# A change to a kernel

A Trainium2 kernel in Tile. Each change is traced through the code before it is run; then its result is given, and at the end why.

## The inputs

From the reference program:

~~~python
D_MODEL = 1024
BATCH = 1
SEQ = 1024
DEPTH = 2
MIX_WIDTH = D_MODEL
A_WIDTH = MIX_WIDTH // 2
B_WIDTH = MIX_WIDTH - A_WIDTH
A_HEADS = 4
A_V_HEAD = A_WIDTH // A_HEADS
A_QK_HEAD = A_V_HEAD // 2
B_HEAD = 64
B_Q_HEADS = B_WIDTH // B_HEAD
B_KV_HEADS = 2
B_REP = B_Q_HEADS // B_KV_HEADS
GRID_W = 64
ROPE_THETA = 10000.0
NUM_BUCKETS = 32
MAX_DISTANCE = 128
Q_BLOCK = 128
EPS = 1e-6
SPLIT_SIZES = [A_WIDTH, A_WIDTH, A_WIDTH, A_WIDTH,
               B_WIDTH, B_KV_HEADS * B_HEAD, B_KV_HEADS * B_HEAD, B_WIDTH]
IN_COLS = sum(SPLIT_SIZES)
SPLIT_POINTS = [int(v) for v in np.cumsum(SPLIT_SIZES)[:-1]]
kernel_name = "hymba_diffattn_gqa_axialrope_encoder"
_drawn_inputs = setup_inputs
def setup_inputs(seed: int = 0) -> dict:
    key = jax.random.key(seed)
    ks = jax.random.split(key, 10)
    f32 = jnp.float32
    x = jax.random.normal(ks[0], (BATCH, SEQ, D_MODEL), f32)
    rel_bias = 0.5 * jax.random.normal(ks[1], (NUM_BUCKETS, A_HEADS), f32)
    pre_norm_g = 1.0 + 0.05 * jax.random.normal(ks[2], (DEPTH, D_MODEL), f32)
    w_in = jax.random.normal(ks[3], (DEPTH, D_MODEL, IN_COLS), f32) * D_MODEL ** -0.5
    diff_lambda = 0.1 * jax.random.normal(ks[4], (DEPTH, 4, A_QK_HEAD), f32)
    diff_subln_g = 1.0 + 0.05 * jax.random.normal(ks[5], (DEPTH, A_V_HEAD), f32)
    q_norm_g = 1.0 + 0.05 * jax.random.normal(ks[6], (DEPTH, B_HEAD), f32)
    k_norm_g = 1.0 + 0.05 * jax.random.normal(ks[7], (DEPTH, B_HEAD), f32)
    w_out = jax.random.normal(ks[8], (DEPTH, MIX_WIDTH, D_MODEL), f32) * MIX_WIDTH ** -0.5
    post_norm_g = 1.0 + 0.05 * jax.random.normal(ks[9], (DEPTH, D_MODEL), f32)
    return {"x": x, "rel_bias": rel_bias, "pre_norm_g": pre_norm_g, "w_in": w_in,
            "diff_lambda": diff_lambda, "diff_subln_g": diff_subln_g,
            "q_norm_g": q_norm_g, "k_norm_g": k_norm_g, "w_out": w_out,
            "post_norm_g": post_norm_g}
def setup_inputs(seed=0):
    import zlib
    import numpy as np
    out = dict(_drawn_inputs(seed))
    spreads = {}
    factors = {'q_norm_g': 8.0, 'k_norm_g': 8.0}
    for name, (base, spread) in spreads.items():
        noise = np.random.default_rng([zlib.crc32(name.encode()), seed]).standard_normal(out[name].shape)
        drawn = base * np.exp(spread * noise) if base else spread * noise
        out[name] = __import__('jax').numpy.asarray(drawn.astype(out[name].dtype))
    for name, factor in factors.items():
        out[name] = (out[name] * factor).astype(out[name].dtype)
    return out
~~~

## The kernel

This version passes the check below.

~~~python
import math
from contextlib import ExitStack
import concourse.bass as bass
import concourse.tile as tile
from concourse import mybir
from concourse.masks import make_identity
from concourse._compat import with_exitstack
F32 = mybir.dt.float32
F32R = mybir.dt.float32r
AF = mybir.ActivationFunctionType
ALU = mybir.AluOpType
AX = mybir.AxisListType
PSUM = bass.MemoryType.PSUM
DRAM = bass.MemoryType.DRAM
P = 128
S = 1024
D = 1024
NT = 8
NK = 8
DEPTH = 2
EPS = 1e-6
AD = 3
BD = 2
CP = 1024
C_AQ, C_AK, C_AV, C_AG, C_BQ, C_BK, C_BG = 0, 512, 1024, 1536, 2048, 2560, 2816
@with_exitstack
def hybrid_encoder(ctx, tc, x, rel_bias, pre_norm_g, w_in, diff_lambda, diff_subln_g,
                   q_norm_g, k_norm_g, w_out, post_norm_g, onehot, rope, out):
    nc = tc.nc
    def pool(name, **kw):
        return ctx.enter_context(tc.tile_pool(name=name, **kw))
    cst = pool("cst", bufs=1)
    sb = pool("sb", bufs=1)
    sm = pool("sm", bufs=1)
    ps = pool("ps", bufs=1, space=PSUM)
    dr = pool("dr", bufs=1, space=DRAM)
    uid = [0]
    def nm(p):
        uid[0] += 1
        return f"{p}{uid[0]}"
    def h_tile(shape, dt=F32):
        return sb.tile(shape, dt, tag="h", name=nm("h"), bufs=10)
    def w_tile(shape, dt=F32R):
        return sb.tile(shape, dt, tag="w", name=nm("w"), bufs=8)
    def e_tile(shape=(P, 1024), dt=F32):
        return sb.tile(list(shape), dt, tag="e", name=nm("e"), bufs=6)
    def y_tile():
        return sb.tile([P, D], F32, tag="y", name=nm("y"), bufs=8)
    def o_tile(shape=(P, 512)):
        return sb.tile(list(shape), F32, tag="o", name=nm("o"), bufs=2)
    def s_tile(n=1, tag="s", bufs=12):
        return sm.tile([P, n], F32, tag=f"{tag}{n}", name=nm("s"), bufs=bufs)
    def ps_s(shape=(P, 1024), dt=F32):
        return ps.tile(list(shape), dt, tag="S", name=nm("pS"), bufs=2)
    def ps_t(shape=(P, 512), dt=F32):
        return ps.tile(list(shape), dt, tag="T", name=nm("pT"), bufs=2)
    def ps_o():
        return ps.tile([P, 512], F32, tag="O", name=nm("pO"), bufs=2)
    def d_tile(shape, name):
        return dr.tile(shape, F32, tag=name, name=name)
    def f(t):
        return t.bitcast(F32)
    def bcast_row(row, n):
        return row.broadcast_to([P, n])
    ident = cst.tile([P, P], F32, tag="ident", name="ident")
    make_identity(nc, ident)
    identr = cst.tile([P, P], F32R, tag="identr", name="identr")
    nc.vector.tensor_copy(identr, ident)
    mhalf = cst.tile([P, 16], F32, tag="mhalf", name="mhalf")
    nc.gpsimd.memset(mhalf, -0.5)
    x1_d = d_tile([S, D], "x1_d")
    def rpow(dst, src, scale, eps):
        n = src.shape[-1]
        nc.vector.tensor_scalar(dst, src, scale, eps, ALU.mult, ALU.add)
        nc.gpsimd.tensor_tensor(dst, dst, mhalf[:, :n], ALU.pow)
    def split(hi, lo, src):
        nc.scalar.copy(hi, src)
        nc.vector.tensor_tensor(lo, src, f(hi), ALU.subtract)
    def new_h(th):
        return [[h_tile([P, 4, 512], F32R) for _ in range(2)] for _ in range(2)]
    def prenorm_a(xt, g, ht, junk):
        ss = s_tile()
        nc.scalar.activation(junk, xt, AF.Square, accum_out=ss)
        rs = s_tile()
        rpow(rs, ss, 1.0 / D, EPS)
        nc.vector.scalar_tensor_tensor(ht, xt, rs, g, ALU.mult, ALU.mult)
    def prenorm_b(t, ht, hT):
        c0 = (t % 4) * P
        for kh in range(2):
            pT = ps_t((P, 4, P))
            for i in range(4):
                k = kh * 4 + i
                nc.tensor.transpose(pT[:, i, :], ht[:, k * P:(k + 1) * P], ident)
            split(hT[0][kh][:, :, c0:c0 + P], hT[1][kh][:, :, c0:c0 + P], pT)
    def load_w(src, c0, n=512):
        his, los = [], []
        for kh in range(2):
            raw = h_tile([P, 4, n])
            hi = w_tile([P, 4, n])
            lo = w_tile([P, 4, n])
            for q in range(2):
                r0 = (kh * 4 + q * 2) * P
                sl = slice(q * 2, q * 2 + 2)
                nc.sync.dma_start(raw[:, sl, :],
                                  src[r0:r0 + 2 * P, c0:c0 + n].rearrange("(k p) c -> p k c", p=P))
                nc.scalar.copy(hi[:, sl, :], raw[:, sl, :])
                nc.gpsimd.tensor_tensor(lo[:, sl, :], raw[:, sl, :], f(hi[:, sl, :]), ALU.subtract)
            his.append(hi)
            los.append(lo)
        return his, los
    def mm_tok(dst, hT, t, w, n=512):
        h, c0 = hT[t // 4], (t % 4) * P
        whi, wlo = w
        for k in range(NK):
            a, b = k // 4, k % 4
            xh = h[0][a][:, b, c0:c0 + P]
            xl = h[1][a][:, b, c0:c0 + P]
            nc.tensor.matmul(dst, xh, whi[a][:, b, :n], start=(k == 0), stop=False)
            nc.tensor.matmul(dst, xh, wlo[a][:, b, :n], start=False, stop=False)
            nc.tensor.matmul(dst, xl, whi[a][:, b, :n], start=False, stop=(k == NK - 1))
    def mm_col(dst, h, w, cb):
        whi, wlo = w
        cs = slice(cb * P, cb * P + P)
        for k in range(NK):
            a, b = k // 4, k % 4
            nc.tensor.matmul(dst, whi[a][:, b, cs], h[0][a][:, b, :], start=(k == 0), stop=False)
            nc.tensor.matmul(dst, whi[a][:, b, cs], h[1][a][:, b, :], start=False, stop=False)
            nc.tensor.matmul(dst, wlo[a][:, b, cs], h[0][a][:, b, :], start=False, stop=(k == NK - 1))
    rep_d = d_tile([4, P, 2048], "rep_d")
    def build_bias_rows():
        rbT = s_tile(4, "rbT", 1)
        nc.sync.dma_start(rbT[:32], rel_bias)
        line_d = d_tile([4, 2048], "line_d")
        for j in range(2):
            oh = e_tile()
            nc.sync.dma_start(oh[:32], onehot[:, j * 1024:j * 1024 + 1024])
            pl = ps_s()
            for i in range(2):
                c = i * 512
                nc.tensor.matmul(pl[:4, c:c + 512], rbT[:32], oh[:32, c:c + 512], start=True, stop=True)
            lt = e_tile()
            nc.vector.tensor_scalar(lt[:4], pl[:4], -1.0, None, ALU.mult)
            nc.sync.dma_start(line_d[:, j * 1024:j * 1024 + 1024], lt[:4])
        for h in range(4):
            nc.sync.dma_start(rep_d[h], line_d[h:h + 1, :].broadcast_to([P, 2048]))
    def layer(l, hT):
        last = l == DEPTH - 1
        lam_init = 0.8 - 0.6 * math.exp(-0.3 * l)
        wl = w_in[l]
        aq_d = d_tile([4, 2, P, S], f"aq_d{l}")
        ak_d = d_tile([4, 2, P, S], f"ak_d{l}")
        av_d = d_tile([4, P, 2, NT, P], f"av_d{l}")
        bq_d = d_tile([P, 8, S], f"bq_d{l}")
        bk_d = d_tile([P, 2, 2, S], f"bk_d{l}")
        bv_d = d_tile([P, 2, NT, P], f"bv_d{l}")
        gsub = cst.tile([P, P], F32, tag="gsub", name=f"gsub{l}")
        neglam = cst.tile([P, 1], F32, tag="neglam", name=f"neglam{l}")
        tabs = h_tile([P, 4, NT, 64])
        def prep():
            dl = o_tile((P, 4, 64))
            nc.sync.dma_start(dl, diff_lambda[l:l + 1].broadcast_to([P, 4, 64]))
            lp = s_tile(2, "lp", 1)
            junk = o_tile((P, 64))
            for j in range(2):
                nc.vector.tensor_tensor(junk, dl[:, 2 * j, :], dl[:, 2 * j + 1, :], ALU.mult)
                nc.vector.tensor_reduce(out=lp[:, j:j + 1], in_=junk, axis=AX.X, op=ALU.add)
            nc.scalar.activation(lp, lp, AF.Exp)
            nc.vector.tensor_tensor(neglam, lp[:, 1:2], lp[:, 0:1], ALU.subtract)
            nc.vector.tensor_scalar(neglam, neglam, 1.0, -lam_init, ALU.mult, ALU.add)
            nc.sync.dma_start(gsub, bcast_row(diff_subln_g[l:l + 1, :], P))
            nc.vector.tensor_scalar(gsub, gsub, 1.0 - lam_init, None, ALU.mult)
            cs_t = e_tile((P, 2, NT, 64))
            nc.sync.dma_start(cs_t, rope)
            for j, gsrc in enumerate((q_norm_g, k_norm_g)):
                g = cst.tile([P, 64], F32, tag="ng", name=nm("ng"))
                gs = cst.tile([P, 64], F32, tag="ngs", name=nm("ngs"))
                nc.sync.dma_start(g, bcast_row(gsrc[l:l + 1, :], 64))
                g2 = g.rearrange("p (i two) -> p i two", two=2)
                gs2 = gs.rearrange("p (i two) -> p i two", two=2)
                nc.vector.tensor_copy(gs2[:, :, 0:1], g2[:, :, 1:2])
                nc.vector.tensor_copy(gs2[:, :, 1:2], g2[:, :, 0:1])
                for i, gg in ((0, g), (1, gs)):
                    nc.vector.tensor_tensor(tabs[:, 2 * j + i], cs_t[:, i],
                                            gg.rearrange("p (o c) -> p o c", o=1).broadcast_to([P, NT, 64]),
                                            ALU.mult)
        ys = [None] * NT
        def gate_post(t, gi, src):
            if ys[t] is None:
                ys[t] = y_tile()
            dst = ys[t][:, gi * 512:gi * 512 + 512]
            nc.scalar.activation(dst, src, AF.Silu)
            if gi == 0:
                d4 = dst.rearrange("p (h c) -> p h c", c=P)
                g4 = gsub.rearrange("p (o c) -> p o c", o=1).broadcast_to([P, 4, P])
                nc.vector.tensor_tensor(d4, d4, g4, ALU.mult)
        def rope_norm(src, t, nh, tab, eps, scale, dst):
            sq = e_tile((P, nh, 64))
            nc.scalar.activation(sq, src, AF.Square)
            ms = s_tile(nh, "ms", 3)
            nc.vector.tensor_reduce(out=ms, in_=sq, axis=AX.X, op=ALU.add)
            ta = tabs[:, tab, t:t + 1, :].broadcast_to([P, nh, 64])
            tb = tabs[:, tab + 1, t:t + 1, :].broadcast_to([P, nh, 64])
            nc.vector.tensor_tensor(dst, src, ta, ALU.mult)
            s4 = src.rearrange("p h (i two) -> p h i two", two=2)
            q4 = sq.rearrange("p h (i two) -> p h i two", two=2)
            b4 = tb.rearrange("p h (i two) -> p h i two", two=2)
            for a in range(2):
                nc.vector.tensor_tensor(q4[:, :, :, a], s4[:, :, :, 1 - a], b4[:, :, :, a], ALU.mult)
            nc.vector.tensor_tensor(dst, dst, sq, ALU.add)
            rpow(ms, ms, scale, eps)
            nc.vector.tensor_tensor(dst, dst, ms.rearrange("p (h o) -> p h o", o=1).broadcast_to([P, nh, 64]),
                                    ALU.mult)
        def bkv_post(t, src):
            kv = src.rearrange("p (h c) -> p h c", c=64)
            kk = e_tile((P, 2, 64))
            rope_norm(kv[:, 0:2], t, 2, 2, EPS, 1.0 / 64, kk)
            st = e_tile((P, 4, 2, 2, 64), F32R)
            for dup in range(2):
                nc.scalar.copy(st[:, 0:2, 0, dup, :], kk)
            for dup in range(2):
                nc.vector.tensor_tensor(st[:, 0:2, 1, dup, :], kk, f(st[:, 0:2, 0, 0, :]), ALU.subtract)
            sv = e_tile((P, 2, 2, 64), F32R)
            split(sv[:, :, 0, :], sv[:, :, 1, :], kv[:, 2:4])
            nc.sync.dma_start(bv_d[:, :, t, :], f(sv).rearrange("p h a c -> p h (a c)"))
            def later():
                pk = ps_t((P, 4, P), F32R)
                for hh in range(2):
                    for hl in range(2):
                        nc.tensor.transpose(pk[:, hh * 2 + hl, :],
                                            st[:, hh, hl].rearrange("p a c -> p (a c)"), identr)
                sk = e_tile((P, 4, P), F32R)
                nc.scalar.copy(sk, f(pk))
                nc.sync.dma_start(bk_d[:, :, :, t * P:(t + 1) * P].rearrange("p a b c -> p (a b) c"), f(sk))
            return later
        def bq_post(t, src):
            qq = e_tile((P, 8, 64))
            rope_norm(src.rearrange("p (h c) -> p h c", c=64), t, 8, 0, 64 * EPS, 1.0, qq)
            st = e_tile((P, 8, 2, 64), F32R)
            nc.scalar.copy(st[:, :, 0, :], qq)
            nc.gpsimd.tensor_tensor(st[:, :, 1, :], qq, f(st[:, :, 0, :]), ALU.subtract)
            def later():
                sq_ = e_tile((P, 8, P), F32R)
                for hh in range(2):
                    pq = ps_t((P, 4, P), F32R)
                    for i in range(4):
                        nc.tensor.transpose(pq[:, i, :], st[:, hh * 4 + i].rearrange("p a c -> p (a c)"), identr)
                    nc.scalar.copy(sq_[:, hh * 4:hh * 4 + 4, :], f(pq))
                nc.sync.dma_start(bq_d[:, :, t * P:(t + 1) * P], f(sq_))
            return later
        def av_post(t, src):
            sv = e_tile((P, 2, 512), F32R)
            split(sv[:, 0, :], sv[:, 1, :], src)
            for hl in range(2):
                nc.sync.dma_start(av_d[:, :, hl, t, :].rearrange("h p c -> p h c"),
                                  f(sv)[:, hl, :].rearrange("p (h c) -> p h c", c=P))
        queue = []
        def tok_chunk(w, post, n=512):
            per = 1024 // n
            for tp in range(NT // per):
                pt = ps_s((P, per, n))
                for j in range(per):
                    t = tp * per + j
                    mm_tok(pt[:, j, :], hT, t, w, n)
                    while len(queue) > 1:
                        queue.pop(0)()
                    more = post(t, pt[:, j, :])
                    if more:
                        queue.append(more)
        def col_chunk(w, dst_d, scale):
            for cb in range(4):
                pt = ps_s()
                for th in range(2):
                    mm_col(pt[:, th * 512:th * 512 + 512], hT[th], w, cb)
                    while queue:
                        queue.pop(0)()
                hi = e_tile(dt=F32R)
                lo = e_tile(dt=F32R)
                nc.scalar.activation(hi, pt, AF.Copy, scale=scale)
                nc.vector.scalar_tensor_tensor(lo, pt, scale, f(hi), ALU.mult, ALU.subtract)
                nc.sync.dma_start(dst_d[cb, 0], f(hi))
                nc.sync.dma_start(dst_d[cb, 1], f(lo))
        w0 = load_w(wl, C_AG)
        prep()
        tok_chunk(w0, lambda t, s: gate_post(t, 0, s))
        tok_chunk(load_w(wl, C_BK, 256), bkv_post, 256)
        if l == 0:
            build_bias_rows()
        tok_chunk(load_w(wl, C_BQ), bq_post)
        col_chunk(load_w(wl, C_AQ), aq_d, -0.125)
        col_chunk(load_w(wl, C_AK), ak_d, 1.0)
        tok_chunk(load_w(wl, C_AV), av_post)
        tok_chunk(load_w(wl, C_BG), lambda t, s: gate_post(t, 1, s))
        av_parts = []
        trans = []
        def step(unit, depth=1):
            more = unit()
            ready = bool(av_parts)
            while len(trans) >= depth:
                trans.pop(0)()
            if ready:
                av_parts.pop(0)()
            trans.append(more)
        def parts_after(parts):
            prev = trans.pop()
            def run():
                prev()
                av_parts.extend(parts)
            trans.append(run)
        def flush():
            while trans or av_parts:
                if trans:
                    trans.pop(0)()
                if av_parts:
                    av_parts.pop(0)()
        def transpose_probs(e, aT, qi):
            c0 = qi * P
            for kh in range(2):
                pT = ps_t((P, 4, P))
                for i in range(4):
                    k = kh * 4 + i
                    nc.tensor.transpose(pT[:, i, :], e[:, k * P:(k + 1) * P], ident)
                split(aT[0][kh][:, :, c0:c0 + P], aT[1][kh][:, :, c0:c0 + P], pT)
        def new_probs():
            return [[w_tile([P, 4, 512]) for _ in range(2)] for _ in range(2)]
        def load_a(h):
            Q = h_tile([P, 2, S], F32R)
            KH = h_tile([P, 2, S], F32R)
            KL = h_tile([P, 2, S], F32R)
            T5 = h_tile([P, 1920])
            V = h_tile([P, 2, NT, P], F32R)
            for half in range(2):
                rows = slice(half * 64, half * 64 + 64)
                nc.sync.dma_start(f(Q)[rows], aq_d[h, half].rearrange("(c p) t -> p c t", p=64))
                nc.sync.dma_start(f(KH)[rows], ak_d[h, 0].rearrange("(c p) t -> p c t", p=64))
                nc.sync.dma_start(f(KL)[rows], ak_d[h, 1].rearrange("(c p) t -> p c t", p=64))
            rows_h = rep_d[h]
            nc.sync.dma_start(T5, bass.AP(tensor=rows_h.tensor, offset=rows_h.offset + 127,
                                          ap=[[2047, P], [1, 1920]]))
            nc.sync.dma_start(f(V), av_d[h])
            return Q, KH, KL, V, T5
        def a_unit(data, t, qi, aT, r0):
            Q, KH, KL, V, T5 = data
            bias = T5[:, 896 - P * t:896 - P * t + 1024]
            es = []
            sums = s_tile(2, "asum", 4)
            for c in range(2):
                pS = ps_s()
                q = Q[:, c, t * P:(t + 1) * P]
                for kh in range(2):
                    n = slice(kh * 512, kh * 512 + 512)
                    nc.tensor.matmul(pS[:, n], q, KH[:, c, n], start=True, stop=False)
                    nc.tensor.matmul(pS[:, n], q, KL[:, c, n], start=False, stop=True)
                e = e_tile()
                m = s_tile()
                nc.vector.tensor_tensor_reduce(out=e, in0=pS, in1=bias, op0=ALU.add, op1=ALU.min,
                                               scale=1.0, scalar=3.0e38, accum_out=m)
                nc.scalar.activation(e, e, AF.Exp, bias=m, scale=-1.0, accum_out=sums[:, c:c + 1])
                es.append(e)
            rec = s_tile(2, "arec", 4)
            nc.vector.reciprocal(rec, sums)
            cc = s_tile()
            nc.gpsimd.tensor_tensor(cc, sums[:, 0:1], rec[:, 1:2], ALU.mult)
            nc.gpsimd.tensor_tensor(cc, cc, neglam, ALU.mult)
            nc.vector.tensor_copy(r0[:, qi:qi + 1], rec[:, 0:1])
            if CP:
                a, b = es[0][:, :CP], es[1][:, :CP]
                nc.gpsimd.tensor_scalar(b, b, cc, 0.0, ALU.mult, ALU.add)
                nc.gpsimd.tensor_tensor(a, a, b, ALU.add)
            if CP < S:
                a, b = es[0][:, CP:], es[1][:, CP:]
                nc.vector.scalar_tensor_tensor(a, b, cc, a, ALU.mult, ALU.add)
            return lambda: transpose_probs(es[0], aT, qi)
        def a_out(h, g, data, aT, r0):
            V = data[3]
            pO = ps_o()
            def part(i):
                for k in (2 * i, 2 * i + 1):
                    a, b = k // 4, k % 4
                    nc.tensor.matmul(pO, V[:, 0, k, :], aT[0][a][:, b, :], start=(k == 0), stop=False)
                    nc.tensor.matmul(pO, V[:, 0, k, :], aT[1][a][:, b, :], start=False, stop=False)
                    nc.tensor.matmul(pO, V[:, 1, k, :], aT[0][a][:, b, :], start=False, stop=(k == NK - 1))
                if i == 3:
                    finish()
            def finish():
                oT = o_tile()
                nc.scalar.copy(oT, pO)
                pT = ps_o()
                p4 = pT.rearrange("p (q c) -> p q c", c=P)
                for qi in range(4):
                    nc.tensor.transpose(p4[:, qi, :], oT[:, qi * P:(qi + 1) * P], ident)
                oq = o_tile((P, P))
                ms = s_tile(4, "oms", 3)
                for qi in range(4):
                    nc.scalar.activation(oq, p4[:, qi, :], AF.Square, accum_out=ms[:, qi:qi + 1])
                fr = s_tile(4, "ofr", 3)
                nc.gpsimd.tensor_tensor(fr, r0, r0, ALU.mult)
                nc.gpsimd.tensor_tensor(ms, ms, fr, ALU.mult)
                nc.gpsimd.tensor_scalar(ms, ms, 1.0 / P, EPS, ALU.mult, ALU.add)
                nc.gpsimd.tensor_tensor(ms, ms, mhalf[:, :4], ALU.pow)
                nc.gpsimd.tensor_tensor(fr, ms, r0, ALU.mult)
                for qi in range(4):
                    yv = ys[g * 4 + qi][:, h * P:(h + 1) * P]
                    nc.vector.scalar_tensor_tensor(yv, p4[:, qi, :], fr[:, qi:qi + 1], yv, ALU.mult, ALU.mult)
            return [lambda i=i: part(i) for i in range(4)]
        for h in range(4):
            data = load_a(h)
            for g in range(2):
                aT = new_probs()
                r0 = s_tile(4, "r0", 3)
                for qi in range(4):
                    step(lambda: a_unit(data, g * 4 + qi, qi, aT, r0), AD)
                parts_after(a_out(h, g, data, aT, r0))
        BV = h_tile([P, 2, NT, P], F32R)
        nc.sync.dma_start(f(BV), bv_d)
        def b_unit(Q, K, j, t, qi, aT, sr):
            pS = ps_s()
            q = Q[:, j, t * P:(t + 1) * P]
            for kh in range(2):
                n = slice(kh * 512, kh * 512 + 512)
                nc.tensor.matmul(pS[:, n], q, K[:, 0, n], start=True, stop=False)
                nc.tensor.matmul(pS[:, n], q, K[:, 1, n], start=False, stop=True)
            m = s_tile()
            nc.vector.tensor_reduce(out=m, in_=pS, axis=AX.X, op=ALU.max, negate=True)
            e = e_tile()
            nc.scalar.activation(e, pS, AF.Exp, bias=m, scale=1.0, accum_out=sr[:, j * 4 + qi:j * 4 + qi + 1])
            return lambda: transpose_probs(e, aT, qi)
        def b_out(hp, g, j, aT, oT, sr):
            kv = hp // 2
            pO = ps_o()
            def part(i):
                for k in (2 * i, 2 * i + 1):
                    a, b = k // 4, k % 4
                    nc.tensor.matmul(pO, BV[:, kv, k, :], aT[0][a][:, b, :], start=(k == 0), stop=False)
                    nc.tensor.matmul(pO, BV[:, kv, k, :], aT[1][a][:, b, :], start=False, stop=(k == NK - 1))
                if i == 3:
                    finish()
            def finish():
                mine = slice(j * 64, j * 64 + 64)
                other = slice(64 - j * 64, 128 - j * 64)
                nc.scalar.copy(oT[mine], pO[other])
                nc.vector.tensor_tensor(oT[mine], oT[mine], pO[mine], ALU.add)
                if j == 0:
                    return
                nc.vector.reciprocal(sr, sr)
                pT = ps_o()
                p4 = pT.rearrange("p (q c) -> p q c", c=P)
                for qi in range(4):
                    nc.tensor.transpose(p4[:, qi, :], oT[:, qi * P:(qi + 1) * P], ident)
                for qi in range(4):
                    for jj in range(2):
                        c0 = 512 + hp * P + jj * 64
                        yv = ys[g * 4 + qi][:, c0:c0 + 64]
                        nc.vector.scalar_tensor_tensor(yv, p4[:, qi, jj * 64:jj * 64 + 64],
                                                       sr[:, jj * 4 + qi:jj * 4 + qi + 1], yv, ALU.mult, ALU.mult)
            return [lambda i=i: part(i) for i in range(4)]
        for kv in range(2):
            K = h_tile([P, 2, S], F32R)
            nc.sync.dma_start(f(K), bk_d[:, kv])
            for pr in range(2):
                hp = kv * 2 + pr
                Q = h_tile([P, 2, S], F32R)
                nc.sync.dma_start(f(Q), bq_d[:, hp * 2:hp * 2 + 2, :])
                for g in range(2):
                    oT = o_tile()
                    sr = s_tile(8, "sr", 3)
                    for j in range(2):
                        aT = new_probs()
                        for qi in range(4):
                            step(lambda: b_unit(Q, K, j, g * 4 + qi, qi, aT, sr), BD)
                        parts_after(b_out(hp, g, j, aT, oT, sr))
        flush()
        gp = h_tile([P, 2, D])
        nc.sync.dma_start(gp[:, 0, :], bcast_row(post_norm_g[l:l + 1, :], D))
        if not last:
            nc.sync.dma_start(gp[:, 1, :], bcast_row(pre_norm_g[l + 1:l + 2, :], D))
        def mm_out(dst, yT, w):
            whi, wlo = w
            for k in range(NK):
                a, b = k // 4, k % 4
                nc.tensor.matmul(dst, yT[:, 0, k, :], whi[a][:, b, :], start=(k == 0), stop=False)
                nc.tensor.matmul(dst, yT[:, 0, k, :], wlo[a][:, b, :], start=False, stop=False)
                nc.tensor.matmul(dst, yT[:, 1, k, :], whi[a][:, b, :], start=False, stop=(k == NK - 1))
        def y_transposed(t):
            yT = h_tile([P, 2, NK, P], F32R)
            for kh in range(2):
                pT = ps_t((P, 4, P))
                for i in range(4):
                    k = kh * 4 + i
                    nc.tensor.transpose(pT[:, i, :], ys[t][:, k * P:(k + 1) * P], ident)
                split(yT[:, 0, kh * 4:kh * 4 + 4, :], yT[:, 1, kh * 4:kh * 4 + 4, :], pT)
            return yT
        yTs = [y_transposed(0)]
        yn = [None] * NT
        ss = [[None] * NT for _ in range(2)]
        def out_half(nh, t, pY):
            if nh == 0:
                yn[t] = y_tile()
            j = o_tile()
            ss[nh][t] = s_tile(1, "oss", 12)
            nc.scalar.activation(j, pY, AF.Square, accum_out=ss[nh][t])
            nc.scalar.copy(yn[t][:, nh * 512:nh * 512 + 512], pY)
        def finish(t):
            rows = slice(t * P, (t + 1) * P)
            xt = e_tile()
            nc.sync.dma_start(xt, x[0, rows, :] if l == 0 else x1_d[rows, :])
            rs = s_tile()
            nc.vector.tensor_tensor(rs, ss[0][t], ss[1][t], ALU.add)
            rpow(rs, rs, 1.0 / D, EPS)
            nc.vector.scalar_tensor_tensor(yn[t], yn[t], rs, gp[:, 0, :], ALU.mult, ALU.mult)
            nc.vector.tensor_tensor(yn[t], yn[t], xt, ALU.add)
            if last:
                nc.sync.dma_start(out[0, rows, :], yn[t])
            else:
                nc.sync.dma_start(x1_d[rows, :], yn[t])
                prenorm_a(yn[t], gp[:, 1, :], yn[t], xt)
        w = load_w(w_out[l], 0)
        for t in range(NT):
            pY = ps_o()
            mm_out(pY, yTs[t], w)
            if t + 1 < NT:
                yTs.append(y_transposed(t + 1))
            out_half(0, t, pY)
        w = load_w(w_out[l], 512)
        hN = []
        for t in range(NT):
            pY = ps_o()
            mm_out(pY, yTs[t], w)
            out_half(1, t, pY)
            finish(t)
            if not last and t % 4 == 3:
                hN.append(new_h(t // 4))
                for u in range(t - 3, t + 1):
                    prenorm_b(u, yn[u], hN[-1])
        return hN
    g0 = h_tile([P, D])
    nc.sync.dma_start(g0, bcast_row(pre_norm_g[0:1, :], D))
    hT = [new_h(0), new_h(1)]
    for t in range(NT):
        xt = e_tile()
        nc.sync.dma_start(xt, x[0, t * P:(t + 1) * P, :])
        ht = e_tile()
        prenorm_a(xt, g0, ht, ht)
        prenorm_b(t, ht, hT[t // 4])
    for l in range(DEPTH):
        hT = layer(l, hT)
def _constants():
    import numpy as np
    rel = np.arange(2047) - 1023
    n = np.abs(rel)
    large = 8 + (np.log(np.maximum(n, 1).astype(np.float32) / np.float32(8))
                 / np.float32(math.log(16)) * np.float32(8)).astype(np.int32)
    bucket = np.where(rel > 0, 16, 0) + np.where(n < 8, n, np.minimum(large, 15))
    onehot = np.zeros((32, 2048), np.float32)
    onehot[bucket, np.arange(2047)] = 1.0
    inv = np.float32(10000.0) ** (-np.arange(0, 32, 2, dtype=np.float32) / np.float32(32))
    tok = np.arange(S)
    ang = np.concatenate([(tok // 64).astype(np.float32)[:, None] * inv,
                          (tok % 64).astype(np.float32)[:, None] * inv], axis=1)
    cos, sin = np.cos(ang), np.sin(ang)
    c2 = np.repeat(cos, 2, axis=1)
    s2 = np.stack([-sin, sin], axis=-1).reshape(S, 64)
    rope = np.stack([c2, s2]).reshape(2, NT, P, 64).transpose(2, 0, 1, 3)
    return onehot, np.ascontiguousarray(rope.astype(np.float32))
_INS = ['x', 'rel_bias', 'pre_norm_g', 'w_in', 'diff_lambda', 'diff_subln_g', 'q_norm_g', 'k_norm_g',
        'w_out', 'post_norm_g']
_OUTS = [((1, 1024, 1024), 'float32')]
def kernel(**inputs):
    import numpy as _np
    import concourse.bacc as _bacc
    import concourse.tile as _tile
    from concourse import mybir as _mybir
    from concourse.bass_utils import run_bass_kernel_spmd as _run
    nc = _bacc.Bacc("TRN2", target_bir_lowering=False, num_devices=1)
    onehot, rope = _constants()
    named = {name: _np.ascontiguousarray(inputs[name]) for name in _INS}
    named["onehot"] = onehot
    named["rope"] = rope
    arrays, args = {}, []
    for name, a in named.items():
        arrays[f"in_{name}_dram"] = a
        args.append(nc.dram_tensor(f"in_{name}_dram", a.shape, _mybir.dt.from_np(a.dtype), kind="ExternalInput").ap())
    for i, (shape, dtype) in enumerate(_OUTS):
        dt = _mybir.dt.from_np(_np.dtype(dtype))
        args.append(nc.dram_tensor(f"out_{i}_dram", shape, dt, kind="ExternalOutput").ap())
    with _tile.TileContext(nc) as tc:
        hybrid_encoder(tc, *args)
    r = _run(nc, [arrays], core_ids=[0])
    got = tuple(r.results[0][f"out_{i}_dram"] for i in range(len(_OUTS)))
    return got[0]
~~~

## The check

Each version is built for the chip and then run in the instruction-level simulator with its race detector on. The run must end, and the outputs must be finite and agree with the reference within bounds. A version can fail by a data race, a semaphore race, a deadlock, NaN or inf, wrong values, a read of memory that it has not written, or a refusal by the build. The simulator fills memory that was never written with NaN and refuses most reads of bytes that still belong to an earlier tile. Tile gives a tile its slot at its first write; tiles of one tag take their slots in the order in which the code first writes them, while other ready work may be reordered; a deadlock over slots is found when the kernel is built.

## Change 1, to the kernel above

~~~diff
--- before.py
+++ after.py
@@ -22,6 +22,7 @@
 AD = 3
 BD = 2
 CP = 1024
+YD = 2
 C_AQ, C_AK, C_AV, C_AG, C_BQ, C_BK, C_BG = 0, 512, 1024, 1536, 2048, 2560, 2816
 @with_exitstack
 def hybrid_encoder(ctx, tc, x, rel_bias, pre_norm_g, w_in, diff_lambda, diff_subln_g,
@@ -44,8 +45,8 @@
         return sb.tile(shape, dt, tag="w", name=nm("w"), bufs=8)
     def e_tile(shape=(P, 1024), dt=F32):
         return sb.tile(list(shape), dt, tag="e", name=nm("e"), bufs=6)
-    def y_tile():
-        return sb.tile([P, D], F32, tag="y", name=nm("y"), bufs=8)
+    def y_tile(shape=(P, D), dt=F32):
+        return sb.tile(list(shape), dt, tag="y", name=nm("y"), bufs=8)
     def o_tile(shape=(P, 512)):
         return sb.tile(list(shape), F32, tag="o", name=nm("o"), bufs=2)
     def s_tile(n=1, tag="s", bufs=12):
@@ -94,38 +95,36 @@
             split(hT[0][kh][:, :, c0:c0 + P], hT[1][kh][:, :, c0:c0 + P], pT)
     def load_w(src, c0, n=512):
         his, los = [], []
-        for kh in range(2):
-            raw = h_tile([P, 4, n])
-            hi = w_tile([P, 4, n])
-            lo = w_tile([P, 4, n])
+        per = 2048 // n
+        for k0 in range(0, NK, per):
+            raw = h_tile([P, per, n])
+            hi = w_tile([P, per, n])
+            lo = w_tile([P, per, n])
+            step = per // 2
             for q in range(2):
-                r0 = (kh * 4 + q * 2) * P
-                sl = slice(q * 2, q * 2 + 2)
+                r0 = (k0 + q * step) * P
+                sl = slice(q * step, q * step + step)
                 nc.sync.dma_start(raw[:, sl, :],
-                                  src[r0:r0 + 2 * P, c0:c0 + n].rearrange("(k p) c -> p k c", p=P))
+                                  src[r0:r0 + step * P, c0:c0 + n].rearrange("(k p) c -> p k c", p=P))
                 nc.scalar.copy(hi[:, sl, :], raw[:, sl, :])
                 nc.gpsimd.tensor_tensor(lo[:, sl, :], raw[:, sl, :], f(hi[:, sl, :]), ALU.subtract)
-            his.append(hi)
-            los.append(lo)
+            his += [hi[:, i, :] for i in range(per)]
+            los += [lo[:, i, :] for i in range(per)]
         return his, los
-    def mm_tok(dst, hT, t, w, n=512):
+    def mm3(dst, xh, xl, wh, wl, k):
+        nc.tensor.matmul(dst, xh, wh, start=(k == 0), stop=False)
+        nc.tensor.matmul(dst, xh, wl, start=False, stop=False)
+        nc.tensor.matmul(dst, xl, wh, start=False, stop=(k == NK - 1))
+    def mm_tok(dst, hT, t, w):
         h, c0 = hT[t // 4], (t % 4) * P
-        whi, wlo = w
         for k in range(NK):
             a, b = k // 4, k % 4
-            xh = h[0][a][:, b, c0:c0 + P]
-            xl = h[1][a][:, b, c0:c0 + P]
-            nc.tensor.matmul(dst, xh, whi[a][:, b, :n], start=(k == 0), stop=False)
-            nc.tensor.matmul(dst, xh, wlo[a][:, b, :n], start=False, stop=False)
-            nc.tensor.matmul(dst, xl, whi[a][:, b, :n], start=False, stop=(k == NK - 1))
+            mm3(dst, h[0][a][:, b, c0:c0 + P], h[1][a][:, b, c0:c0 + P], w[0][k], w[1][k], k)
     def mm_col(dst, h, w, cb):
-        whi, wlo = w
         cs = slice(cb * P, cb * P + P)
         for k in range(NK):
             a, b = k // 4, k % 4
-            nc.tensor.matmul(dst, whi[a][:, b, cs], h[0][a][:, b, :], start=(k == 0), stop=False)
-            nc.tensor.matmul(dst, whi[a][:, b, cs], h[1][a][:, b, :], start=False, stop=False)
-            nc.tensor.matmul(dst, wlo[a][:, b, cs], h[0][a][:, b, :], start=False, stop=(k == NK - 1))
+            mm3(dst, w[0][k][:, cs], w[1][k][:, cs], h[0][a][:, b, :], h[1][a][:, b, :], k)
     rep_d = d_tile([4, P, 2048], "rep_d")
     def build_bias_rows():
         rbT = s_tile(4, "rbT", 1)
@@ -143,7 +142,41 @@
             nc.sync.dma_start(line_d[:, j * 1024:j * 1024 + 1024], lt[:4])
         for h in range(4):
             nc.sync.dma_start(rep_d[h], line_d[h:h + 1, :].broadcast_to([P, 2048]))
-    def layer(l, hT):
+    def prep(l):
+        lam_init = 0.8 - 0.6 * math.exp(-0.3 * l)
+        gsub = cst.tile([P, P], F32, tag="gsub", name=f"gsub{l}")
+        neglam = cst.tile([P, 1], F32, tag="neglam", name=f"neglam{l}")
+        tabs = h_tile([P, 4, NT, 64])
+        dl = o_tile((P, 4, 64))
+        nc.sync.dma_start(dl, diff_lambda[l:l + 1].broadcast_to([P, 4, 64]))
+        lp = s_tile(2, "lp", 1)
+        junk = o_tile((P, 64))
+        for j in range(2):
+            nc.vector.tensor_tensor(junk, dl[:, 2 * j, :], dl[:, 2 * j + 1, :], ALU.mult)
+            nc.vector.tensor_reduce(out=lp[:, j:j + 1], in_=junk, axis=AX.X, op=ALU.add)
+        nc.scalar.activation(lp, lp, AF.Exp)
+        nc.vector.tensor_tensor(neglam, lp[:, 1:2], lp[:, 0:1], ALU.subtract)
+        nc.vector.tensor_scalar(neglam, neglam, 1.0, -lam_init, ALU.mult, ALU.add)
+        nc.sync.dma_start(gsub, bcast_row(diff_subln_g[l:l + 1, :], P))
+        nc.vector.tensor_scalar(gsub, gsub, 1.0 - lam_init, None, ALU.mult)
+        cs_t = e_tile((P, 2, NT, 64))
+        nc.sync.dma_start(cs_t, rope)
+        for j, gsrc in enumerate((q_norm_g, k_norm_g)):
+            g = cst.tile([P, 64], F32, tag="ng", name=nm("ng"))
+            gs = cst.tile([P, 64], F32, tag="ngs", name=nm("ngs"))
+            nc.sync.dma_start(g, bcast_row(gsrc[l:l + 1, :], 64))
+            g2 = g.rearrange("p (i two) -> p i two", two=2)
+            gs2 = gs.rearrange("p (i two) -> p i two", two=2)
+            nc.vector.tensor_copy(gs2[:, :, 0:1], g2[:, :, 1:2])
+            nc.vector.tensor_copy(gs2[:, :, 1:2], g2[:, :, 0:1])
+            for i, gg in ((0, g), (1, gs)):
+                nc.vector.tensor_tensor(tabs[:, 2 * j + i], cs_t[:, i],
+                                        gg.rearrange("p (o c) -> p o c", o=1).broadcast_to([P, NT, 64]),
+                                        ALU.mult)
+        return tabs, gsub, neglam
+    def first_weights(l):
+        return load_w(w_in[l], C_BK, 256), load_w(w_in[l], C_BQ)
+    def layer(l, hT, w_kv, w_q, tabs, gsub, neglam):
         last = l == DEPTH - 1
         lam_init = 0.8 - 0.6 * math.exp(-0.3 * l)
         wl = w_in[l]
@@ -153,36 +186,6 @@
         bq_d = d_tile([P, 8, S], f"bq_d{l}")
         bk_d = d_tile([P, 2, 2, S], f"bk_d{l}")
         bv_d = d_tile([P, 2, NT, P], f"bv_d{l}")
-        gsub = cst.tile([P, P], F32, tag="gsub", name=f"gsub{l}")
-        neglam = cst.tile([P, 1], F32, tag="neglam", name=f"neglam{l}")
-        tabs = h_tile([P, 4, NT, 64])
-        def prep():
-            dl = o_tile((P, 4, 64))
-            nc.sync.dma_start(dl, diff_lambda[l:l + 1].broadcast_to([P, 4, 64]))
-            lp = s_tile(2, "lp", 1)
-            junk = o_tile((P, 64))
-            for j in range(2):
-                nc.vector.tensor_tensor(junk, dl[:, 2 * j, :], dl[:, 2 * j + 1, :], ALU.mult)
-                nc.vector.tensor_reduce(out=lp[:, j:j + 1], in_=junk, axis=AX.X, op=ALU.add)
-            nc.scalar.activation(lp, lp, AF.Exp)
-            nc.vector.tensor_tensor(neglam, lp[:, 1:2], lp[:, 0:1], ALU.subtract)
-            nc.vector.tensor_scalar(neglam, neglam, 1.0, -lam_init, ALU.mult, ALU.add)
-            nc.sync.dma_start(gsub, bcast_row(diff_subln_g[l:l + 1, :], P))
-            nc.vector.tensor_scalar(gsub, gsub, 1.0 - lam_init, None, ALU.mult)
-            cs_t = e_tile((P, 2, NT, 64))
-            nc.sync.dma_start(cs_t, rope)
-            for j, gsrc in enumerate((q_norm_g, k_norm_g)):
-                g = cst.tile([P, 64], F32, tag="ng", name=nm("ng"))
-                gs = cst.tile([P, 64], F32, tag="ngs", name=nm("ngs"))
-                nc.sync.dma_start(g, bcast_row(gsrc[l:l + 1, :], 64))
-                g2 = g.rearrange("p (i two) -> p i two", two=2)
-                gs2 = gs.rearrange("p (i two) -> p i two", two=2)
-                nc.vector.tensor_copy(gs2[:, :, 0:1], g2[:, :, 1:2])
-                nc.vector.tensor_copy(gs2[:, :, 1:2], g2[:, :, 0:1])
-                for i, gg in ((0, g), (1, gs)):
-                    nc.vector.tensor_tensor(tabs[:, 2 * j + i], cs_t[:, i],
-                                            gg.rearrange("p (o c) -> p o c", o=1).broadcast_to([P, NT, 64]),
-                                            ALU.mult)
         ys = [None] * NT
         def gate_post(t, gi, src):
             if ys[t] is None:
@@ -214,11 +217,11 @@
             kv = src.rearrange("p (h c) -> p h c", c=64)
             kk = e_tile((P, 2, 64))
             rope_norm(kv[:, 0:2], t, 2, 2, EPS, 1.0 / 64, kk)
-            st = e_tile((P, 4, 2, 2, 64), F32R)
+            st = y_tile((P, 2, 2, 2, 64), F32R)
             for dup in range(2):
-                nc.scalar.copy(st[:, 0:2, 0, dup, :], kk)
+                nc.scalar.copy(st[:, :, 0, dup, :], kk)
             for dup in range(2):
-                nc.vector.tensor_tensor(st[:, 0:2, 1, dup, :], kk, f(st[:, 0:2, 0, 0, :]), ALU.subtract)
+                nc.vector.tensor_tensor(st[:, :, 1, dup, :], kk, f(st[:, :, 0, 0, :]), ALU.subtract)
             sv = e_tile((P, 2, 2, 64), F32R)
             split(sv[:, :, 0, :], sv[:, :, 1, :], kv[:, 2:4])
             nc.sync.dma_start(bv_d[:, :, t, :], f(sv).rearrange("p h a c -> p h (a c)"))
@@ -228,18 +231,18 @@
                     for hl in range(2):
                         nc.tensor.transpose(pk[:, hh * 2 + hl, :],
                                             st[:, hh, hl].rearrange("p a c -> p (a c)"), identr)
-                sk = e_tile((P, 4, P), F32R)
+                sk = y_tile((P, 4, P), F32R)
                 nc.scalar.copy(sk, f(pk))
                 nc.sync.dma_start(bk_d[:, :, :, t * P:(t + 1) * P].rearrange("p a b c -> p (a b) c"), f(sk))
             return later
         def bq_post(t, src):
             qq = e_tile((P, 8, 64))
             rope_norm(src.rearrange("p (h c) -> p h c", c=64), t, 8, 0, 64 * EPS, 1.0, qq)
-            st = e_tile((P, 8, 2, 64), F32R)
+            st = y_tile((P, 8, 2, 64), F32R)
             nc.scalar.copy(st[:, :, 0, :], qq)
             nc.gpsimd.tensor_tensor(st[:, :, 1, :], qq, f(st[:, :, 0, :]), ALU.subtract)
             def later():
-                sq_ = e_tile((P, 8, P), F32R)
+                sq_ = y_tile((P, 8, P), F32R)
                 for hh in range(2):
                     pq = ps_t((P, 4, P), F32R)
                     for i in range(4):
@@ -254,18 +257,17 @@
                 nc.sync.dma_start(av_d[:, :, hl, t, :].rearrange("h p c -> p h c"),
                                   f(sv)[:, hl, :].rearrange("p (h c) -> p h c", c=P))
         queue = []
-        def tok_chunk(w, post, n=512):
+        def tok_chunk(w, post, n=512, tiles=range(NT), delay=2):
             per = 1024 // n
-            for tp in range(NT // per):
-                pt = ps_s((P, per, n))
-                for j in range(per):
-                    t = tp * per + j
-                    mm_tok(pt[:, j, :], hT, t, w, n)
-                    while len(queue) > 1:
-                        queue.pop(0)()
-                    more = post(t, pt[:, j, :])
-                    if more:
-                        queue.append(more)
+            for j, t in enumerate(tiles):
+                if j % per == 0:
+                    pt = ps_s((P, per, n))
+                mm_tok(pt[:, j % per, :], hT, t, w)
+                while len(queue) >= delay:
+                    queue.pop(0)()
+                more = post(t, pt[:, j % per, :])
+                if more:
+                    queue.append(more)
         def col_chunk(w, dst_d, scale):
             for cb in range(4):
                 pt = ps_s()
@@ -279,21 +281,27 @@
                 nc.vector.scalar_tensor_tensor(lo, pt, scale, f(hi), ALU.mult, ALU.subtract)
                 nc.sync.dma_start(dst_d[cb, 0], f(hi))
                 nc.sync.dma_start(dst_d[cb, 1], f(lo))
-        w0 = load_w(wl, C_AG)
-        prep()
-        tok_chunk(w0, lambda t, s: gate_post(t, 0, s))
-        tok_chunk(load_w(wl, C_BK, 256), bkv_post, 256)
+        lo4, hi4 = range(4), range(4, 8)
+        tok_chunk(w_kv, bkv_post, 256, lo4, 3)
+        tok_chunk(w_q, bq_post, 512, lo4)
+        tok_chunk(w_kv, bkv_post, 256, hi4, 3)
+        tok_chunk(w_q, bq_post, 512, hi4)
         if l == 0:
             build_bias_rows()
-        tok_chunk(load_w(wl, C_BQ), bq_post)
         col_chunk(load_w(wl, C_AQ), aq_d, -0.125)
         col_chunk(load_w(wl, C_AK), ak_d, 1.0)
         tok_chunk(load_w(wl, C_AV), av_post)
+        tok_chunk(load_w(wl, C_AG), lambda t, s: gate_post(t, 0, s))
         tok_chunk(load_w(wl, C_BG), lambda t, s: gate_post(t, 1, s))
         av_parts = []
         trans = []
+        late = []
         def step(unit, depth=1):
             more = unit()
+            for i, (n, fn) in enumerate(late):
+                late[i] = (n - 1, fn)
+            while late and late[0][0] <= 0:
+                late.pop(0)[1]()
             ready = bool(av_parts)
             while len(trans) >= depth:
                 trans.pop(0)()
@@ -312,6 +320,8 @@
                     trans.pop(0)()
                 if av_parts:
                     av_parts.pop(0)()
+                while late:
+                    late.pop(0)[1]()
         def transpose_probs(e, aT, qi):
             c0 = qi * P
             for kh in range(2):
@@ -359,8 +369,7 @@
             rec = s_tile(2, "arec", 4)
             nc.vector.reciprocal(rec, sums)
             cc = s_tile()
-            nc.gpsimd.tensor_tensor(cc, sums[:, 0:1], rec[:, 1:2], ALU.mult)
-            nc.gpsimd.tensor_tensor(cc, cc, neglam, ALU.mult)
+            nc.vector.scalar_tensor_tensor(cc, sums[:, 0:1], neglam, rec[:, 1:2], ALU.mult, ALU.mult)
             nc.vector.tensor_copy(r0[:, qi:qi + 1], rec[:, 0:1])
             if CP:
                 a, b = es[0][:, :CP], es[1][:, :CP]
@@ -398,9 +407,11 @@
                 nc.gpsimd.tensor_scalar(ms, ms, 1.0 / P, EPS, ALU.mult, ALU.add)
                 nc.gpsimd.tensor_tensor(ms, ms, mhalf[:, :4], ALU.pow)
                 nc.gpsimd.tensor_tensor(fr, ms, r0, ALU.mult)
-                for qi in range(4):
-                    yv = ys[g * 4 + qi][:, h * P:(h + 1) * P]
-                    nc.vector.scalar_tensor_tensor(yv, p4[:, qi, :], fr[:, qi:qi + 1], yv, ALU.mult, ALU.mult)
+                def write():
+                    for qi in range(4):
+                        yv = ys[g * 4 + qi][:, h * P:(h + 1) * P]
+                        nc.vector.scalar_tensor_tensor(yv, p4[:, qi, :], fr[:, qi:qi + 1], yv, ALU.mult, ALU.mult)
+                late.append((YD, write))
             return [lambda i=i: part(i) for i in range(4)]
         for h in range(4):
             data = load_a(h)
@@ -469,25 +480,27 @@
                             step(lambda: b_unit(Q, K, j, g * 4 + qi, qi, aT, sr), BD)
                         parts_after(b_out(hp, g, j, aT, oT, sr))
         flush()
-        gp = h_tile([P, 2, D])
-        nc.sync.dma_start(gp[:, 0, :], bcast_row(post_norm_g[l:l + 1, :], D))
+        g_post = e_tile()
+        nc.sync.dma_start(g_post, bcast_row(post_norm_g[l:l + 1, :], D))
         if not last:
-            nc.sync.dma_start(gp[:, 1, :], bcast_row(pre_norm_g[l + 1:l + 2, :], D))
+            g_pre = e_tile()
+            nc.sync.dma_start(g_pre, bcast_row(pre_norm_g[l + 1:l + 2, :], D))
         def mm_out(dst, yT, w):
-            whi, wlo = w
             for k in range(NK):
-                a, b = k // 4, k % 4
-                nc.tensor.matmul(dst, yT[:, 0, k, :], whi[a][:, b, :], start=(k == 0), stop=False)
-                nc.tensor.matmul(dst, yT[:, 0, k, :], wlo[a][:, b, :], start=False, stop=False)
-                nc.tensor.matmul(dst, yT[:, 1, k, :], whi[a][:, b, :], start=False, stop=(k == NK - 1))
+                mm3(dst, yT[0][:, k, :], yT[1][:, k, :], w[0][k], w[1][k], k)
         def y_transposed(t):
-            yT = h_tile([P, 2, NK, P], F32R)
+            if t == NT - 1:
+                yT = [e_tile((P, NK, P), F32R) for _ in range(2)]
+            else:
+                both = h_tile([P, 2, NK, P], F32R)
+                yT = [both[:, i] for i in range(2)]
             for kh in range(2):
                 pT = ps_t((P, 4, P))
                 for i in range(4):
                     k = kh * 4 + i
                     nc.tensor.transpose(pT[:, i, :], ys[t][:, k * P:(k + 1) * P], ident)
-                split(yT[:, 0, kh * 4:kh * 4 + 4, :], yT[:, 1, kh * 4:kh * 4 + 4, :], pT)
+                sl = slice(kh * 4, kh * 4 + 4)
+                split(yT[0][:, sl, :], yT[1][:, sl, :], pT)
             return yT
         yTs = [y_transposed(0)]
         yn = [None] * NT
@@ -506,13 +519,13 @@
             rs = s_tile()
             nc.vector.tensor_tensor(rs, ss[0][t], ss[1][t], ALU.add)
             rpow(rs, rs, 1.0 / D, EPS)
-            nc.vector.scalar_tensor_tensor(yn[t], yn[t], rs, gp[:, 0, :], ALU.mult, ALU.mult)
+            nc.vector.scalar_tensor_tensor(yn[t], yn[t], rs, g_post, ALU.mult, ALU.mult)
             nc.vector.tensor_tensor(yn[t], yn[t], xt, ALU.add)
             if last:
                 nc.sync.dma_start(out[0, rows, :], yn[t])
             else:
                 nc.sync.dma_start(x1_d[rows, :], yn[t])
-                prenorm_a(yn[t], gp[:, 1, :], yn[t], xt)
+                prenorm_a(yn[t], g_pre, yn[t], xt)
         w = load_w(w_out[l], 0)
         for t in range(NT):
             pY = ps_o()
@@ -521,28 +534,33 @@
                 yTs.append(y_transposed(t + 1))
             out_half(0, t, pY)
         w = load_w(w_out[l], 512)
+        nxt = None
+        if not last:
+            nxt = (*first_weights(l + 1), *prep(l + 1))
         hN = []
         for t in range(NT):
             pY = ps_o()
             mm_out(pY, yTs[t], w)
             out_half(1, t, pY)
             finish(t)
-            if not last and t % 4 == 3:
-                hN.append(new_h(t // 4))
-                for u in range(t - 3, t + 1):
+            if not last:
+                if t in (3, 6):
+                    hN.append(new_h(t // 4))
+                for u in {3: range(4), 6: (4, 5, 6), 7: (7,)}.get(t, ()):
                     prenorm_b(u, yn[u], hN[-1])
-        return hN
-    g0 = h_tile([P, D])
+        return hN, nxt
+    g0 = e_tile()
     nc.sync.dma_start(g0, bcast_row(pre_norm_g[0:1, :], D))
     hT = [new_h(0), new_h(1)]
     for t in range(NT):
-        xt = e_tile()
+        xt = y_tile()
         nc.sync.dma_start(xt, x[0, t * P:(t + 1) * P, :])
         ht = e_tile()
         prenorm_a(xt, g0, ht, ht)
         prenorm_b(t, ht, hT[t // 4])
+    given = (*first_weights(0), *prep(0))
     for l in range(DEPTH):
-        hT = layer(l, hT)
+        hT, given = layer(l, hT, *given)
 def _constants():
     import numpy as np
     rel = np.arange(2047) - 1023
~~~

### Trace

1. Hunks in order.
- `YD = 2` added; `y_tile` takes a shape and dtype (tag y, 8 slots).
- `load_w` uses `per = 2048 // n` and returns per-k lists; `mm3` replaces three matmul bodies (tags h, w).
- `prep` moves out of `layer` and returns `tabs, gsub, neglam`; `first_weights` added.
- `bkv_post`/`bq_post` move `st`, `sk`, `sq_` from e to y; `st` shrinks to (P,2,2,2,64).
- `tok_chunk` takes `tiles` and `delay`; chunk order changes, AG moves behind AV.
- `late` added to `step`/`flush`; `a_out` defers its y write (tag O, 2 PSUM slots).
- `cc` is computed by one vector instruction.
- `gp` becomes two e tiles; yT for t=7 becomes two e tiles.
- Next-layer weights and tables are fetched inside the current layer; prenorm of the next layer is split at t=3, 6, 7.
- Startup `g0` goes to e and `xt` to y.

2. `load_w` indices. n=512: per=4, k0=0,4, step=2, `r0 = (k0 + q * step) * P` gives rows 0, 256, 512, 768. n=256: per=8, one trip, step=4, rows 0 and 512. A tile is 8 KiB in both cases, as before. `his` has 8 entries, k=0..7 in order. The local `step` hides nothing that `load_w` calls.

3. `mm3` order. `mm_tok`: (xh,wh), (xh,wl), (xl,wh), the same three products. `mm_col` passes `w[0][k][:, cs], w[1][k][:, cs], h[0].., h[1]..`: whi·h0, whi·h1, wlo·h0, as before. `start` falls on the first product at k=0, `stop` on the third at k=7. For n=256 two groups share a bank, but each is finished before the next group's start clears the bits. The Trainium skill says that clear touches bits and not data, so a finished sum survives.

4. `st` shape. `st[:, :, 0, dup, :]` is [P,2,64], equal to `kk`; all hh, hl, dup cells are written: hi for both dups, lo for both dups. `st[:, hh, hl]` flattens to 128 columns. No unwritten cell is read.

5. Chunks. kv on t=0..3 with delay 3: the queue reaches 3 entries, and at t=3 one is popped. q on t=0..3 with delay 2 pops down to 1 before each append. kv and q on t=4..7 repeat this. `pt` is made at j=0 (per 4) or at j=0,2 (per 2), so every pt slice read has been filled. Live y tiles are at most three `st` plus the outputs of `later`, under 8. Does `ys` meet them in tag y? `col_chunk` drains with `while queue`, and AG follows it in the code, so the 8 slots return before `ys` fills them. `gate_post` gi=0 comes ahead of gi=1 and ahead of any `a_out` write.

6. Names. `given = (*first_weights(0), *prep(0))` is w_kv, w_q, tabs, gsub, neglam, matching `layer(l, hT, w_kv, w_q, tabs, gsub, neglam)`. `layer` returns `hN, nxt`; on the last layer that is `[]` and None, unpacked only when the loop is over. gsub and neglam have one slot each: layer 0 reads gsub in `gate_post` and neglam in `a_unit`, both earlier in code than `prep(1)`. No stale value and no cycle arises.

7. `cc`: sums0 * neglam * rec1, with `neglam` a [P,1] scalar operand in SBUF and all fp32; legal on the vector engine. Its gpsimd reader is a tracked dependency.

8. Deferred write, counted. With AD=3, the parts of group 0 are queued when t3' runs in u6; p0 in u7, p1 u8, p2 u9, p3 u10, which calls `finish` and appends (2, write). In u11 the count is 1 and the next group's p0 writes a new pO. In u12 the write runs. O slots: pO0 is freed by `nc.scalar.copy(oT, pO)`, pT0 is held, pO1 takes pO0's slot. pT1 comes in u14, two steps past the write, and has pT0's slot. No cycle with two slots.

9. End of the a units under BD=2. b0 pops t29 and t30; b1 runs t31'; b2 finishes group 6; b4 writes it; b6 finishes group 7; b8 writes it. The O tile of b group 0 (b7) takes pO of group 7, already copied. `flush` empties `late` in any case, ahead of `y_transposed(0)`. `ofr4` and `r0` with 3 slots hold: fr is written each 4 steps and read 2 steps later.

10. Tag e in the tail, 6 slots: g_post, g_pre, two for yT7 make 4 held. `cs_t` is a transient fifth, then `xt` uses the two left. `cs_t` frees once `tabs` is written, which needs an h slot. Layer 1's `sq`, `kk`, `sv` come after the last xt; g_post, g_pre and yT7 depend on nothing later.

11. Tag w in the tail, 8 slots. The first w_out half holds 4, the second 4. `first_weights(1)` wants 6: kv hi/lo and q's first pair take the 4 that the first loop frees. q's second pair needs slots of the second half, freed only by `mm_out` of t=7, which stands later in the code. Is that a deadlock? The blocked writes are a scalar copy and a gpsimd subtract; other ready work may be reordered past them. `mm_out(pY, yTs[t], w)`, `out_half` and `finish` write no later w tile, so they can proceed and free the slots. What the wait does hold is q's second `raw`, one h slot.

12. Tag h with that raw held, 10 slots. Order of first writes: yT0..6 (with w_out raws between), raw kv, raw q1, raw q2, tabs, hN0 ×4, hN1 ×4. Before the second loop: 7 + raw q2 + tabs = 9. At t=3, yT0..3 are gone: 3+1+1+4 = 9. At t=6, yT4..6 are gone: 0+1+1+8 = 10, exactly full. mm_out(7) then reads yT7 from tag e and writes pY; none of it needs h, so raw q2 frees. This closes without a cycle, with no slot to spare.

13. Prenorm split: t=3 does u=0..3, t=6 does 4,5,6 into hN[1], t=7 does 7 at c0=384. `finish(u)` has run for each u. All columns of both hN halves are written before layer 1 reads them. yn slots: yn[t] takes the slot of a `ys` already transposed, as `y_transposed(t + 1)` stands before `out_half(0, t, pY)`. Tag o gets dl and junk between the loops; both free by vector work alone.

14. Startup: hT 8, tabs 1, one raw at a time = 10 h slots; w 6 of 8; g0 plus ht in e. AQ's load gets its second pair of w slots from the kv weights, which finish earlier in code. The size maximum of each tag is unchanged, so space does not grow.

15. Weighing. Arithmetic and indices agree with the old form. The riskiest new access is the prefetch of `w_q`'s second pair, whose slots are freed by code that follows it; it is closed by `mm_out(pY, yTs[t], w)` at t=7 needing neither w nor h slots, and by the count of exactly 10 in h. If the scheduler could not pass that write, a slot deadlock would be the failure. The forecast is a pass.

Verdict before the run: it passes the check (chance of passing: 82 in 100).

### Result

The version passed the check.

## Why change 1 passed

A near version was refused by the build:

~~~text
ValueError: Not enough space for pool "sm" with 1.625 kb per partition, max_allocated=0 in MemoryType.SB. There was 1.21875 kb per partition left
  Pool allocated at kernel.py:32
  line 604, in kernel: hybrid_encoder(tc, *args)
~~~

From that version to this one:

~~~diff
--- before.py
+++ after.py
@@ -145,6 +145,6 @@
     def prep(l):
         lam_init = 0.8 - 0.6 * math.exp(-0.3 * l)
-        gsub = cst.tile([P, P], F32, tag="gsub", name=f"gsub{l}", bufs=2)
-        neglam = cst.tile([P, 1], F32, tag="neglam", name=f"neglam{l}", bufs=2)
+        gsub = cst.tile([P, P], F32, tag="gsub", name=f"gsub{l}")
+        neglam = cst.tile([P, 1], F32, tag="neglam", name=f"neglam{l}")
         tabs = h_tile([P, 4, NT, 64])
         dl = o_tile((P, 4, 64))
~~~

The version holds on SBUF space by 128 bytes. The `sm` tags add up to 52 slots, and 52 × 32 B is the message's 1.625 kb. The near version put `bufs=2` on `gsub` and `neglam`, adding 512 B and, at 32 B padding, 32 B per partition. That left 1.21875 kb for `sm` and the build refused it. Without `bufs=2` 1.75 kb is left, against 1.625 kb. The rule comes from the message; the slot count from the code.

One slot each is enough although `prep(l + 1)` now writes them inside layer `l`. Layer 0's last reads, `gate_post` with `gi == 0` for `gsub` and `a_unit` for `neglam`, stand earlier in the code than that call, so the new tile waits for finished work.

The other tight place is `nxt = (*first_weights(l + 1), *prep(l + 1))`. The second `w_q` pair waits for slots that `mm_out(pY, yTs[t], w)` frees at t=7, while tag h reaches exactly 10 of 10. Because it only reads `yTs[t]` and `w` and writes `pY`, that product needs no h or w slot, and the build found no deadlock.

On a chip. No chip run of this version is shown, and a pass in the simulator leaves that open.

The trace in hindsight. The forecast was right. Steps 6, 11 and 12 carry it, with step 14 on space. Step 5 is false in "kv and q on t=4..7 repeat this": the second kv pass starts with two queued entries and pops at t=5, 6 and 7, where the first popped once, at t=3; the queue still never exceeds three. Step 2 is false in "as before" for n=256: the old tile there was `[P, 4, 256]`, 4 KiB, and the new one is 8 KiB; this costs no space, because the slots of tags h and w were already 8 KiB. Step 14's "space does not grow" is right, but the 128 B margin went uncounted. Recounted and sound: 9, 9 and 10 h slots, and the deferred write in u12 before pT1 in u14. The pass settles step 11's doubt whether the scheduler would pass the blocked `w_q` copies; that step rested on reordering that the code does not print.

To carry over. When a change moves the next layer's setup into the current layer, check that the last reads of each single-slot tile precede the new write, and that blocked prefetch tiles wait only for work needing no slot they hold. Before giving such a tile a second slot, add up the remaining SBUF in bytes.
